# A change to a kernel

A Trainium2 kernel in raw Bass. Each change is traced through the code before it is run; then its result is given, and at the end why.

## The inputs

From the reference program:

~~~python
D_MODEL = 2048
BATCH = 1
SEQ = 256
DEPTH = 1
HEAD_DIM = 128
N_MIX_HEADS = D_MODEL // HEAD_DIM
A_HEADS = N_MIX_HEADS // 4
B_HEADS = (N_MIX_HEADS - A_HEADS) // 2
C_HEADS = N_MIX_HEADS - A_HEADS - B_HEADS
A_DK = HEAD_DIM
A_DV = HEAD_DIM
A_W = A_HEADS * A_DK
B_W = B_HEADS * HEAD_DIM
C_W = C_HEADS * HEAD_DIM
MIX_W = A_W + B_W + C_W
IN_SPLITS = [A_W, A_W, A_W, A_W, B_W, B_W, B_W, B_HEADS, C_W, C_W, C_W]
IN_COLS = sum(IN_SPLITS)
A_CHUNK = 64
B_Q_BLOCK = 128
C_BLOCK = 256
C_TOPK = 3
C_Q_BLOCK = 64
D_FF = 5632
CONV_W = 3
PLE_DIM = 256
EPS = 1e-6
TINY = 1e-30
NEG = -1e30
MIX_WIDTH = D_MODEL
BLOCK = 128
SWA_HEADS = 16
SWA_KV_HEADS = 2
SWA_HEAD_DIM = 64
SWA_GROUP = SWA_HEADS // SWA_KV_HEADS
WINDOW = 128
REL_BUCKETS = 32
REL_MAX_DIST = 128
MLA_HEADS = 8
MLA_Q_RANK = 384
MLA_KV_RANK = 128
MLA_NOPE_DIM = 128
MLA_ROPE_DIM = 64
MLA_V_DIM = 128
MLA_QK_DIM = MLA_NOPE_DIM + MLA_ROPE_DIM
ROPE_THETA = 10000.0
D_FF_2 = 4 * D_MODEL
OFF_SWA_Q = 0
def setup_inputs(seed=0):
    out = dict(first_inputs(seed))
    for name, value in second_inputs(seed + 1).items():
        if name != "x":
            out[name + "_2"] = value
    return out
def setup_inputs(seed=0):
    import zlib
    import numpy as np
    out = dict(_drawn_inputs(seed))
    spreads = {}
    factors = {'attn_norm': 3.946,
     'fox_bf': 4.395,
     'hgrn_onorm': 8.0,
     'fox_qnorm': 8.0,
     'fox_knorm': 8.0,
     'moba_qnorm': 8.0,
     'moba_knorm': 8.0,
     'ffn_norm': 4.233,
     'conv_b': 8.0,
     'ple_norm': 64.0,
     'b_mod_2': 5.096,
     'attn_norm_g_2': 8.0,
     'swa_sinks_2': 200.0,
     'rel_bias_2': 12.301,
     'mla_q_norm_g_2': 31.587,
     'mla_kv_norm_g_2': 38.469,
     'mlp_norm_g_2': 22.836,
     'final_norm_g_2': 21.845}
    for name, (base, spread) in spreads.items():
        noise = np.random.default_rng([zlib.crc32(name.encode()), seed]).standard_normal(out[name].shape)
        drawn = base * np.exp(spread * noise) if base else spread * noise
        out[name] = __import__('jax').numpy.asarray(drawn.astype(out[name].dtype))
    for name, factor in factors.items():
        out[name] = (out[name] * factor).astype(out[name].dtype)
    return out
~~~

## The kernel

This version passes the check below. Parts that the changes do not touch are left out, as marked.

~~~python
from contextlib import ExitStack
import numpy as np
import concourse.bass as bass
from concourse import mybir
F32 = mybir.dt.float32
F32R = mybir.dt.float32r
ACT = mybir.ActivationFunctionType
ALU = mybir.AluOpType
AX = mybir.AxisListType
P = 128
T = 256
DM = 2048
# ... lines 13 to 40 left out
RAW = 4
# ... lines 42 to 53 left out
def stages(*names):
    return {n: i + 1 for i, n in enumerate(names)}
class Counts:
    def __init__(self, eng, **start):
        self.eng, self.n, self.i, self.per = eng, dict(start), None, {}
    def val(self, name, value):
        step = self.per.get(name, 0)
        return value + self.i * step if step else value
    def loop(self, times, body, **per):
        before = dict(self.n)
        with self.eng.Fori(0, times) as i:
            self.i, self.per = i, per
            body()
        up = {k: self.n[k] - before[k] for k in self.n}
        assert all(up[k] == per.get(k, 0) for k in up), (up, per)
        self.i, self.per = None, {}
# ... lines 70 to 77 left out
HA = timed((H_EXP, "exp_nf"), (H_EXP, "lb_exp"), (H_LN, "ln"), (H_SIGQ, "sig_q"),
           *[(H_LV + H_STEP * n + 1, f"exp{m}") for n, m in enumerate(LVL + [128])], (H_GATE, "sig_g"),
           (H_END, "at01"), (H_END + 1, "sq"), (H_END + 2, "rms"))
HV = timed((H_EXP, "lb_d"), (H_LNIN, "ln_in"), (H_SCAN, "w_free_q"), (H_SILUQ, "silu_q"),
           *[(H_LV + H_STEP * n + d, f"{w}{m}") for n, m in enumerate(LVL + [128]) for d, w in ((0, "dec"), (1, "kq"))],
           (H_GATE + 1, "silu_g"), (H_END + 2, "rstd"), (H_END + 4, "done"))
HP = timed(*[(H_LV + H_STEP * n, f"lvl{m}") for n, m in enumerate([0] + LVL + [128])],
           (H_END + 1, "o"), (H_END + 2, "var"), (H_END + 4, "rstd"))
def build(nc, a):
    ctx = ExitStack()
    with ctx:
# ... lines 89 to 91 left out
        def sem(name):
            return ctx.enter_context(nc.semaphore(name))
        raw = at("raw", [P, RAW, 2048], 0)
# ... lines 95 to 104 left out
        tk_a = at("tk_a", [P, 3, T], 140)
        xm = at("xm", [P, KB // 2, 2, T], 144, F32R)
        cum = at("cum", [P, A_H, T], 132)
        gsig = at("gsig", [P, A_H, T], 128)
        sec = at("sec", [P, 37, T], 144)
        xd = at("xd", [P, KB, 2, T + 2], 148, F32R)
        sec2 = at("sec2", [P, U_IN2 + 1, T], 96)
        lat = at("lat", [P, 28, T], 148)
        vlat = at("vlat", [P, 2, MLA_H * HD], 168)
        xlat = at("xlat", [P, 4, 2, T], 136, F32R)
        S0, S1 = 0, 19
        ident = at("ident", [P, P], 181)
        ones = at("ones", [P, P], 181.5)
        dist = at("dist", [P, T], 182)
        causal = at("causal", [P, T], 183)
        par = at("par", [P, NPAR], 184)
        mod = at("mod", [P, 6 * KB], 185.75)
        modp = at("modp", [P, NMOD], 186.25)
        gmod = at("gmod", [P, 2 * KB], 187)
        small = at("small", [P, 64], 187.125)
        stat = lambda J, n: small[:, 8 * (J % 3) + 2 * n:8 * (J % 3) + 2 * n + 2]
        fqt = small[:, 24:24 + 2 * B_H]
        gsc = at("gsc", [P, 2], 187.375)
        T0 = 187.5
        sq = at("sq", [P, 2, 4, T], T0)
        rstd = at("rstd", [P, T + 2], T0 + 9)
        yn = at("yn", [P, 4, T], T0 + 10.25)
        tb = at("tb", [P, 2, T + 2], T0 + 14.5)
        tk = at("tk", [P, 2, T], T0 + 10)
        pin = at("pin", [P, 2, T], T0 + 12)
        crow = at("crow", [KB, P], T0 + 14)
        cexp = at("cexp", [KB, P], T0 + 14.5)
        sqs = at("sqs", [P, 4, T], T0 + 15)
        kk = at("kk", [P, A_H, T], T0)
        kq = at("kq", [P, A_H, T], T0 + 4)
        atd = at("atd", [P, 2, 512], T0 + 8)
        at01 = at("at01", [P, 512], T0 + 12)
        vtok = at("vtok", [P, 2, 512], T0 + 14)
        hmask = at("hmask", [P, 8, P], 128 + 8)
        prob = at("prob", [P, 3, 3 * P], T0)
        probT = at("probT", [P, 2, 3 * P], T0 + 4.5)
        vt = at("vt", [P, 2 * P], T0 + 9)
        vfox = at("vfox", [P, 2, B_H * HD], 144 + 2 * B_H)
        vmoba = at("vmoba", [P, 2, C_H * HD], 144 + 19 + 2 * C_H)
        rtok = small[:, 40:42]
        gtmp = at("gtmp", [B_H, T], T0 + 17)
        fsum = at("fsum", [B_H, T], T0 + 17)
        fkey = at("fkey", [P, T], T0 + 18, F32R)
        hsq = at("hsq", [P, 2, 512], T0)
        hsql = at("hsql", [P, 2, 512], T0 + 6, F32R)
        hsqh = at("hsqh", [P, 2, 512], T0 + 10, F32R)
        hrs = at("hrs", [P, T], T0 + 4)
        hpair = at("hpair", [P, T], T0 + 5, F32R)
        strip = at("strip", [P, 2 * B_H - 1 + P], T0 + 19, F32R)
        apair = at("apair", [P, T], T0 + 1, F32R)
        pick = at("pick", [P, 2 * B_H], T0 + 19.625, F32R)
        hsq4 = at("hsq4", [P, 4, T], 136)
        hvr = at("hvr", [P, 2, T], 142)
        cossin = at("cossin", [P, 2, T], T0 + 17)
        perm = at("perm", [P, 2 * P + MLA_R // 2], T0 + 19)
        rtmp = at("rtmp", [P, 2, T], 98)
        relb = at("relb", [REL + 1, SWA_H], 180.5)
        oneh = at("oneh", [REL + 1, 384], T0 + 12)
        rrow = at("rrow", [SWA_H, 384], T0 + 13.5)
        acc = [[at("acc00", [P, 1024], T0), at("acc01", [P, 1024], T0 + 4)],
               [at("acc10", [P, 1024], T0 + 14), at("acc11", [P, 1024], 176.25)]]
        up = at("up", [P, 2, T], 144)
        yf = at("yf", [P, 2, T], 146)
        hs = at("hs", [P, CH, 2, T], 148, F32R)
        hs2 = [at("hs2a", [P, CH, 2, T], 128, F32R), at("hs2b", [P, CH, 2, T], 64, F32R)]
        y = at("y", [P, KB, T], 96)
        ytok = at("ytok", [P, 2, KB // 2 * P], 128)
        rcol = small[:, 24:26]
        rstd_b = at("rstd_b", [P, T + 2], 146)
        px = at("px", [P, 2, 2, T], 148 + 2 * CH_LAST, F32R)
        hg = at("hg", [P, 2, T + 2], 164)
        cv = at("cv", [P, 2, T], 166.25)
        gel = at("gel", [P, CH, T], 168.25)
        tap_col = lambda n, j, i: par[:, COLS["conv"][0] + 4 * (CH * n + j) + i:COLS["conv"][0] + 4 * (CH * n + j) + i + 1]
        PS = [ctx.enter_context(nc.psum_tensor(f"ps{i}", [P, 512], F32)) for i in range(8)]
# ... lines 185 to 190 stand in the diff
        s_dch = sem("dve_chain")
        s_par, s_p, s_c, s_hm, s_cs, s_cact = map(sem, (
            "params_loaded", "p_loaded", "c_loaded", "hmask_loaded", "cossin_loaded", "c_exp_ready"))
        s_crow, s_cw, s_cb = map(sem, ("c_silu_ready", "c_silu_written", "c_spread"))
        s_x = [sem(f"x_loaded{g}") for g in range(4)]
        s_w0, s_const = sem("first_half_loaded"), sem("constants_loaded")
        s_hc, s_scl, s_tap = sem("low_half_copied"), sem("block_scaled"), sem("last_tap_ready")
        s_ones = sem("ones_ready")
        s_sqr = sem("squares_merged")
        s_w2 = sem("third_half_loaded")
        s_pick, s_fT, s_fq = sem("selectors_ready"), sem("gate_sums_transposed"), sem("gate_sums_by_query")
        s_sh = sem("shift_split")
        s_ch, s_cl = sem("latent_hi_ready"), sem("latent_pair_ready")
        s_sq, s_sqh, s_sqs, s_ssq, s_rms, s_yn, s_yh, s_xs = map(sem, (
            "squares_ready", "squares_halved", "squares_added", "square_sums", "rms_ready", "normed",
            "x_hi_ready", "x_pair_ready"))
        s_ha, s_hv, s_hp = map(sem, ("hgrn_act", "hgrn_dve", "hgrn_pe"))
        s_hsq, s_hss, s_hrms, s_hr, s_hb, s_hn, s_qk = map(sem, (
            "head_squares", "head_square_sums", "head_rms", "head_rstd", "head_rstd_spread",
            "head_normed", "qk_ready"))
        s_hlow = sem("head_squares_low")
        s_accT, s_accx = sem("sums_transposed"), sem("sums_added")
        s_rspread, s_rtok = sem("root_as_columns"), sem("root_by_token_ready")
        s_vT, s_vt, s_fa, s_fv = map(sem, ("v_transposed", "v_tokens", "gate_act", "gate_dve"))
        s_sc, s_lg, s_nm, s_ex, s_pr, s_tr, s_pt, s_pv, s_oe = map(sem, (
            "scores_ready", "scores_taken", "neg_max_ready", "exp_ready", "probs_ready",
            "probs_transposed", "probsT_copied", "pv_ready", "out_taken"))
        s_rl, s_rp, s_rr, s_rw, s_rb = map(sem, (
            "rel_loaded", "rel_rows_psum", "rel_rows_sbuf", "rel_rows_written", "bias_loaded"))
        s_pm, s_kvr = map(sem, ("rope_swapped", "rope_done"))
        s_conv, s_gel, s_hy, s_hh, s_h = map(sem, ("conv_ready", "gelu_ready", "h_ready", "h_hi_ready", "h_pair_ready"))
        s_ps, s_pled = map(sem, ("ple_sigmoid", "ple_added"))
        s_lsq, s_rcol, s_rrow, s_yx = map(sem, ("last_squares", "root_by_token", "root_spread", "x_weighted"))
        s_fin, s_out = map(sem, ("final_ready", "out_stored"))
        s_yT, s_ftok = map(sem, ("first_half_transposed", "first_half_by_token_ready"))
        block = ctx.enter_context(nc.Block())
        cols = lambda name: par[:, COLS[name][0]:COLS[name][0] + COLS[name][1]]
        col = lambda name, k=0: par[:, COLS[name][0] + k:COLS[name][0] + k + 1]
        SH1, SC1, G1, SH2, SC2, G2 = (mod[:, KB * i:KB * (i + 1)] for i in range(6))
        GAIN = {**{n: cols(n) for n in ("attn", "ffn", "ple")}, "attn2": gmod[:, 0:KB], "mlp2": gmod[:, KB:2 * KB]}
        FIRST = {}
        u0 = b0 = 0
        for name, nu, nb in (("A", U_A, 14), ("B", U_B, 16), ("C", U_C, 15), ("out", U_OUT, 16), ("outb", U_OUT, 16),
                             ("ffn1", U_FFN1 - KB // 4, 2 * (D_FF // P) + CH * NC1), ("plep", U_PLEP, 8),
                             ("down1", KB // 4, KB), ("pleg", U_PLEG, 16),
                             ("in2", U_IN2, U_IN2), ("uq", U_UQ, 6), ("ukv", U_UKV, 8),
                             ("out2", U_OUT, 16), ("out2b", U_OUT, 16), ("ffn2", U_FFN2, NC2 * (CH + KB))):
            FIRST[name] = (u0, b0)
            u0 += nu
            b0 += nb
        FIRST["end"] = (u0, b0)
        FREE_AT_END = [(b0 - 4 + n) % 4 for n in range(3)] + [7]
        assert u0 == UNITS
        J_FOX, J_MOBA, J_SWA, J_MLA = 0, B_H, B_H + C_H, B_H + C_H + SWA_H
        J_END = J_MLA + MLA_H
        N_ATTN, N_FFN, N_PLE, N_ATTN2, N_MLP2, N_FINAL = range(6)
        XS = {}
        n = 0
        for name, k in (("attn", 16), ("mix", 16), ("ffn", 16), ("p", 2), ("ple", 16), ("attn2", 16),
                        ("mix2", 16), ("mlp2", 16), ("mlp2n", 16)):
            XS[name] = n
            n += k
        RSTD = {n: rstd_a if n == N_ATTN else rstd_b if n == N_ATTN2 else rstd for n in range(6)}
        def gemm_blocks(kind, h):
            if kind == "full":
                return [(0, [(t, 8 * h + t) for t in range(8)], h == 0, h == 1)]
            if kind == "eight":
                return [(h, [(t, t) for t in range(8)], True, True)]
            if kind == "quad":
                return [(2 * h + b, [(4 * b + k, k) for k in range(4)], True, True) for b in range(2)]
            raise ValueError(kind)
        NBLK = {"full": 1, "eight": 2, "quad": 4}
        XPAIR = [xs[:, k, :, :] for k in range(KB)]
        XFFN = XPAIR[0:8] + [xc[:, k, :, :] for k in range(8)]
        XP = [px[:, k, :, :] for k in range(2)]
        XD = [xd[:, k, :, :] for k in range(KB)]
        XOF = {"attn": XPAIR, "ffn": XFFN, "ple": XPAIR, "attn2": XD, "mlp2": XD}
        SPLIT_COLS = {U_A + U_B - 1: (32, 64), FIRST["in2"][0] + U_IN2 - 1: (64, P)}
        XLAT = [xlat[:, k, :, :] for k in range(4)]
        XMIX = {"out": [xm[:, k, :, :] for k in range(KB // 2)] + XPAIR[8:16], "out2": XPAIR[8:16] + XPAIR[0:8]}
# ... lines 271 to 277 left out
        FIRST_BLOCKS, ENTRY_SUMS = 4, {5: (0, 1), 6: (2,), 7: (3,)}
        MOD_UNIT = 5
        JOB_LAG = 3
        LEVELS = LVL + [128]
        FOX_V, FOX_J, MOBA_N = 8, 13, 2 * U_C - 9
        MIX_AT = 29
        HN_BANK = (4, 5, 7, 6)
        MOBA_J = 1
        REL_AT, VT_AT, LAT, SWA_EARLY = 24, 8, 21, 8
        MLA_J = 2
        SQ_EIGHT, SQ_QUAD, SQ_PLE = 5, 3, 10
        SUMS = lambda n: n + 3 if n else 0
        summed_to = lambda n, i=0: sqs[:, n % 2, :] if n else sqs[:, i, :]
        MERGES = lambda n: 3 * (n - 1) if n else 0
        def share(n, i, first, end):
            i, m = i - first, end - first
            return range(n * i // m, n * (i + 1) // m) if 0 <= i < m else ()
        normed_in = lambda u: share(KB, u, 3, 14)
        LATE_MODS = 18
        POOL_MODS = NMOD - LATE_MODS
        fox_steps = lambda i: share(B_H + JOB_LAG, i, FOX_J, MOBA_N)
        moba_steps = lambda i: share(C_H + JOB_LAG, i, MOBA_J, 2 * U_OUT - 1)
        SWA_STEP = [9, 10, 12, 13, 15, 16, 18, 19, 24, 25, 27, 28, 30, 31, 33, 34, 35, 36, 37]
        swa_steps = lambda i: [s for s, at_half in enumerate(SWA_STEP) if at_half == i]
        mla_steps = lambda i: share(MLA_H + JOB_LAG, i, MLA_J, 2 * U_OUT - 1)
        out_taken = lambda steps, i: [j - JOB_LAG for j in steps(i) if j >= JOB_LAG]
        qt = lambda t: slice(t * P, (t + 1) * P)
        into = lambda j: strip[:, 2 * B_H - 1 - j:2 * B_H - 1 - j + P]
        spread = lambda j: pick[:, j:j + 1].to_broadcast([P, P])
        low_rows = lambda n: slice(32, 32 + n)
        acc_cols = lambda t, first, n: acc[t][first // 1024][:, first % 1024:first % 1024 + n]
        part = lambda t: slice(P * t, P * (2 * t + 1))
        keys = lambda t: P * (t + 1)
        TOK = {}
        for first, n, tile in ((8, A_H, vtok), (U_A + 2 * B_H, B_H, vfox), (U_A + U_B + 2 * C_H, C_H, vmoba)):
            for k in range(4):
                TOK[first + k] = (tile, 0, 512, k, 4)
            for k in range(n - 4):
                TOK[first + 4 + k] = (tile, 512, T, k, 2)
        TOK_BANKS = {512: 2, T: 1}
        assert all(n in (4, 6) for n in (A_H, B_H, C_H))
        def fox_job(h):
            return dict(scores=lambda t: [(sec[:, S0 + h, qt(t)], sec[:, S0 + B_H + h, 0:keys(t)]),
                                          (spread(h), fkey[:, 0:keys(t)])],
                        bias=causal, scale=1.0, slope=None, sink=None, row=lambda t: fqt[:, B_H * t + h:B_H * t + h + 1],
                        v=[vfox[:, q, h * P:(h + 1) * P] for q in range(2)], rows=slice(0, P), out=mix[:, A_H + h, :])
        def moba_job(h):
            return dict(scores=lambda t: [(sec[:, S1 + h, qt(t)], sec[:, S1 + C_H + h, 0:keys(t)])],
                        bias=dist, scale=None, slope=SLOPES[h], sink=None,
                        v=[vmoba[:, q, h * P:(h + 1) * P] for q in range(2)], rows=slice(0, P), out=mix[:, A_H + B_H + h, :])
        SWA_V, SWA_K, SWA_Q, CQ, CKV, KR = 0, (1, U_IN2), (2, 3, 4, 5, 10, 11, 12, 13), 6, 9, 14
        KR_HALF, KEY_ROWS = (KR, U_IN2), (slice(0, MLA_R), slice(MLA_R, P))
        QN, QR, KN, VN = 0, 8, 12, 20
        LATENT_BANKS = [2 if key else 1 for key in KEY_HALVES]
        FIRST_KEY = KEY_HALVES.index(1)
        _dst = [iter([lat[:, o + q:o + q + 2, :].rearrange("p a t -> p (a t)") for o, n in parts for q in range(0, n, 2)])
                for parts in (((QR, 4), (QN, 8)), ((VN, 8), (KN, 8)))]
        assert 168 == 148 + VN
        LATENT_DST = [[next(_dst[key]) for _ in range(1 + key)] for key in KEY_HALVES]
        VALUE_HALF = {n: g for g, n in enumerate([n for n, key in enumerate(KEY_HALVES) if key][0:2])}
        for n, g in VALUE_HALF.items():
            LATENT_DST[n] = [vlat[:, t, 512 * g:512 * (g + 1)] for t in range(2)]
        ROPE = [sec2[:, KR, :]] + [lat[:, QR + q, :] for q in range(4)]
        ROPE_AT = 5
        def swa_job(h):
            r = slice(SWA_D * (h % 2), SWA_D * (h % 2) + SWA_D)
            assert SWA_KV == 2 and 2 * SWA_D == P
            return dict(scores=lambda t: [(sec2[:, SWA_Q[h // 2], qt(t)], sec2[:, SWA_K[h % 2], 0:keys(t)])],
                        bias=tbias[:, h, ::-1], scale=SWA_D ** -0.5, slope=None, sink=col("sink", h),
                        v=[vt[:, qt(q)] for q in range(2)], rows=r, out=mix[r, h // 2, :])
        def mla_job(h):
            return dict(scores=lambda t: [(lat[:, QN + h, qt(t)], lat[:, KN + h, 0:keys(t)]),
                                          (lat[:, QR + h // 2, qt(t)], sec2[:, KR_HALF[h % 2], 0:keys(t)])],
                        bias=causal, scale=(MLA_N + MLA_R) ** -0.5, slope=None, sink=None,
                        v=[vlat[:, q, h * P:(h + 1) * P] for q in range(2)], rows=slice(0, P), out=mix[:, 8 + h, :])
        @block.sync
        def _(sp):
            def load_x(g):
                sp.dma_start(x[:, 4 * g:4 * g + 4, :], a["x"][:, 4 * g:4 * g + 4, :]).then_inc(s_x[g], 16)
            sp.dma_start(par[:, :], a["par"]).then_inc(s_par, 16)
# ... lines 358 to 366 stand in the diff
                sp.dma_start(raw[:, u, :], a["w"][u, :, :]).then_inc(s_raw[u], 16)
            for dst, src in ((ident[:, :], a["ident"]), (dist[:, :], a["dist"]), (causal[:, :], a["causal"])):
                sp.dma_start(dst, src).then_inc(s_const, 16)
            sp.dma_start(hmask[:, :, :], a["hmask"]).then_inc(s_hm, 16)
# ... lines 371 to 384 stand in the diff
                             ytok[:, q, :].rearrange("p (a t) -> p a t", t=T)).then_inc(s_out, 16)
                for k, n in ((8, 4),) if q == 0 else ((12, 2), (14, 2)):
                    sp.wait_ge(s_fin, (k + n) // 2 - 4)
                    sp.dma_start(a["out"][:, k:k + n, :], y[:, k:k + n, :]).then_inc(s_out, 16)
            sp.wait_ge(s_out, 80)
# ... lines 390 to 396 stand in the diff
            pool.dma_start(c_dram, crow[:, :]).then_inc(s_cw, 16)
            pool.wait_ge(s_cw, 16)
            pool.dma_start(cb[:, :], bass.AP(tensor=c_dram.tensor, offset=0, ap=[[0, P], [1, KB * P]])).then_inc(s_cb, 16)
            with pool.Fori(0, POOL_MODS // MOD_SLOTS - 1) as i:
                for n in range(MOD_SLOTS):
                    pool.wait_ge(s_modu, i * MOD_SLOTS + n + 1)
                    pool.dma_start(modraw[:, n:n + 1, :],
                                   a["wmod"][bass.ds(i * MOD_SLOTS + (MOD_SLOTS + n), 1), :, :]
                                   .rearrange("a p n -> p a n")).then_inc(s_modl[n], 16)
            def mod_loads(m0, m1):
                for m in range(m0, m1):
                    pool.wait_ge(s_modu, m - MOD_SLOTS + 1)
                    pool.dma_start(modraw[:, m % MOD_SLOTS, :], a["wmod"][m, :, :]).then_inc(s_modl[m % MOD_SLOTS], 16)
            pool.wait_ge(s_xs, XS["p"] + 2)
            pool.dma_start(relb[:, :], a["rel"]).then_inc(s_rl, 16)
            pool.dma_start(oneh[:, :], a["oneh"]).then_inc(s_rl, 16)
            mod_loads(POOL_MODS, POOL_MODS + MOD_SLOTS)
            pool.wait_ge(s_rr, 1)
            pool.dma_start(rel_dram, rrow[:, :]).then_inc(s_rw, 16)
            pool.wait_ge(s_rw, 16)
            pool.wait_ge(s_used, 2 * FIRST["in2"][0])
            for g in range(4):
                src = bass.AP(tensor=rel_dram.tensor, offset=g * 4 * 384, ap=[[1, P], [384, 4], [1, T]])
                pool.dma_start(tbias[:, 4 * g:4 * g + 4, :], src).then_inc(s_rb, 16)
            mod_loads(POOL_MODS + MOD_SLOTS, POOL_MODS + 2 * MOD_SLOTS)
            pool.wait_ge(s_ssq, SUMS(N_ATTN2 + 1))
            pool.dma_start(cossin[:, :, :], a["cossin"]).then_inc(s_cs, 16)
            pool.dma_start(perm[:, :], a["perm"]).then_inc(s_cs, 16)
            mod_loads(POOL_MODS + 2 * MOD_SLOTS, NMOD)
        @block.tensor
        def _(pe):
            c, low_next = Counts(pe, h=0, b=0, hp=0), [False]
            def high_run(kind, src, half, hh, b, opens):
                hi = wh[:, hh % HS, :]
                pe.wait_ge(s_round, c.val("h", hh + 1))
                for bi, tiles, first, last in gemm_blocks(kind, half):
                    if opens and first and b + bi >= 4:
                        pe.wait_ge(s_evac, c.val("b", b + bi - 3))
                    for n, (t, k) in enumerate(tiles):
                        m = nc.tensor.matmul(PS[(b + bi) % 4][:, :], hi[:, t * P:(t + 1) * P], src[k].rearrange("p a t -> p (a t)"),
                                             start=opens and first and n == 0, stop=last and n == len(tiles) - 1,
                                             skip_group_check=True)
                return m
            def low_run(kind, src, half, hh, b, opens):
                lo = wl[:, hh % HS, :]
                pe.wait_ge(s_split, c.val("h", hh + 1))
                for bi, tiles, first, last in gemm_blocks(kind, half):
                    if opens and first and b + bi >= 4:
                        pe.wait_ge(s_evac, c.val("b", b + bi - 3))
                    for n, (t, k) in enumerate(tiles):
                        m = nc.tensor.matmul(PS[(b + bi) % 4][:, 0:T], lo[:, t * P:(t + 1) * P], src[k][:, 0, :],
                                             start=opens and first and n == 0, stop=last and n == len(tiles) - 1,
                                             skip_group_check=True)
                return m
            def paired_unit(kind, src):
                hh, b = c.n["h"], c.n["b"]
                runs = (low_run, high_run) if low_next[0] else (high_run, low_run)
                for n, run in enumerate(runs):
                    for half in range(2):
                        m = run(kind, src, half, hh + half, b, n == 0)
                        if n == 1:
                            m.then_inc(s_used, 1)
                low_next[0] = not low_next[0]
                c.n["h"] += 2
                c.n["b"] += NBLK[kind]
            def unit(kind, src, xwait=None, between=None, joined=False, split=False, paired=False):
                if paired:
                    paired_unit(kind, src)
                    return
                low_next[0] = False
                for half in range(2):
                    if between:
                        between(half)
                    hh, b = c.n["h"], c.n["b"]
                    pe.wait_ge(s_split if joined or split else s_round, c.val("h", hh + 1))
                    hi, lo = wh[:, hh % HS, :], wl[:, hh % HS, :]
                    for bi, tiles, first, last in gemm_blocks(kind, half):
                        if first and b + bi >= 4:
                            pe.wait_ge(s_evac, c.val("b", b + bi - 3))
                        out = PS[(b + bi) % 4]
                        for n, (t, k) in enumerate(tiles):
# ... lines 478 to 489 left out
                            elif joined:
# ... lines 491 to 496 left out
                        if not joined and not split:
                            pe.wait_ge(s_split, c.val("h", hh + 1))
                            for n, (t, k) in enumerate(tiles):
# ... lines 500 to 504 left out
            def token_unit(u, between):
                tile, at_col, width, e, of = TOK[u]
                ks = 1024 // width
                for half in range(2):
                    between(half)
                    hh, b = c.n["h"], c.n["b"]
                    pe.wait_ge(s_split, hh + 1)
# ... lines 512 to 618 left out
            def first_blocks():
                for h in range(2 * FIRST_BLOCKS):
# ... lines 621 to 625 left out
                    if h:
                        pe.wait_ge(s_split, h + 1)
                    for g in range(2):
# ... lines 629 to 646 left out
                        if h == 0:
                            pe.wait_ge(s_split, 1)
# ... lines 649 to 690 left out
            def down(buf):
                c.n["hp"] += CH
                pe.wait_ge(s_h, c.n["hp"])
                for g in range(4):
# ... lines 695 to 697 left out
                    for e in range(4):
                        hh = c.n["h"]
                        pe.wait_ge(s_split, hh + 1)
# ... lines 701 to 741 left out
            for _ in range(2 * U_PLEP):
                hh, b = c.n["h"], c.n["b"]
                pe.wait_ge(s_split, hh + 1)
# ... lines 745 to 798 left out
            for n in range(2 * (U_UQ + U_UKV)):
# ... lines 800 to 814 left out
                        nc.tensor.matmul(PS[4 + r % 2][:, 0:T], perm[:, 0:P], ROPE[r], start=True, stop=True).then_inc(s_pm, 1)
                if n == FIRST_KEY:
                    pe.wait_ge(s_cl, 4)
                hh, b, nb = c.n["h"], c.n["b"], LATENT_BANKS[n]
                pe.wait_ge(s_split, hh + 1)
                src = XLAT[3:4] if KEY_HALVES[n] else XLAT[0:3]
                for q in range(nb):
                    pe.wait_ge(s_evac, b + q - 3)
                    if n in VALUE_HALF:
                        out, xh, xl = PS[(b + q) % 4], src[0][:, 0, qt(q)], src[0][:, 1, qt(q)]
                        hi, lo = wh[:, hh % HS, 0:512], wl[:, hh % HS, 0:512]
                        nc.tensor.matmul(out[:, :], xh, hi, start=True, stop=False)
                        nc.tensor.matmul(out[:, :], xh, lo, start=False, stop=False)
                        m = nc.tensor.matmul(out[:, :], xl, hi, start=False, stop=True)
                        continue
                    for r in range(2):
                        out = PS[(b + q) % 4][:, r * T:(r + 1) * T]
                        for k, pair in enumerate(src):
                            t = (2 * q + r) * len(src) + k
                            hi, lo = wh[:, hh % HS, t * P:(t + 1) * P], wl[:, hh % HS, t * P:(t + 1) * P]
                            nc.tensor.matmul(out, hi, pair[:, 0, :], start=k == 0, stop=False)
                            nc.tensor.matmul(out, hi, pair[:, 1, :], start=False, stop=False)
                            m = nc.tensor.matmul(out, lo, pair[:, 0, :], start=False, stop=k == len(src) - 1)
                m.then_inc(s_used, 1)
                c.n["h"] += 1
                c.n["b"] += nb
            def mla(i):
                if i == MLA_J:
                    pe.wait_ge(s_evac, FIRST["out2"][1])
                for j in mla_steps(i):
                    if j == 0:
                        pe.wait_ge(s_kvr, len(ROPE))
                    job_step(J_MLA, mla_job, MLA_H, j)
            eights("mix2", XMIX["out2"], mla)
            pe.wait_ge(s_sh, 4)
            ups(XD, name="mlp2", late_sums=N_MLP2, joined=True, paired=False)
            ups(XD, joined=True, paired=False)
            pe.wait_ge(s_xs, XS["mlp2n"] + KB)
            for _ in range(NC2 // 2 - 1):
                for q in range(2):
                    down_rows(hs2[q])
                    ups(XPAIR)
            down_rows(hs2[0])
            c.n["hp"] += CH
            pe.wait_ge(s_h, c.n["hp"])
            def token_sums(src, first, last):
                for t in range(2):
                    m = nc.tensor.matmul(PS[4 + t][:, 0:1], src[:, qt(t)], ones[:, 0:1], start=first, stop=last)
                m.then_inc(s_ssq, 1)
            for u in range(KB // 2):
                unit("eight", hpairs(hs2[1]), paired=u < KB // 2 - 2)
            assert c.n["h"] == 2 * UNITS and c.n["b"] == FIRST["end"][1]
            pe.wait_ge(s_sqs, SUMS(N_FINAL) + 1)
            token_sums(summed_to(N_FINAL), True, False)
            for k in range(4):
                pe.wait_ge(s_lsq, k + 1)
                token_sums(sq[:, 1, (k + 2) % 4, :], False, k == 3)
            def by_token(n):
                t, g = divmod(n, 2)
                for k in range(4):
                    m = nc.tensor.transpose(PS[FREE_AT_END[n]][:, k * P:(k + 1) * P], y[:, 4 * g + k, qt(t)], ident[:, :])
                m.then_inc(s_yT, 1)
            pe.wait_ge(s_yx, KB // 2)
            pe.wait_ge(s_evac, FIRST["end"][1] - 1)
            by_token(0)
            by_token(1)
            pe.wait_ge(s_rcol, 1)
            for t in range(2):
                m = nc.tensor.matmul(PS[6][:, qt(t)], rcol[:, t:t + 1].to_broadcast([P, P]), ident[:, :], start=True, stop=True)
            m.then_inc(s_rrow, 1)
            by_token(2)
            by_token(3)
        @block.scalar
        def _(act):
            c, SCALED_OF = Counts(act, h=0, b=0, t=0, g=0, y=0, k=0, a=0, u=0), []
            def rnd(h):
                if h < 2 * UNITS:
                    u = h // 2
                    if h == 0:
                        act.wait_ge(s_w0, 16)
# ... lines 895 to 904 stand in the diff
                                         ACT.Copy).then_inc(s_round, 1)
            def step(after=None, between=None, first=None, late=None):
                for q in range(2):
                    if first and q == 0:
                        first()
                    rnd(c.n["h"] + LOOK)
                    c.n["h"] += 1
                    if after and q == 0:
                        after()
                    if late and q == 1:
                        late()
                    if between:
                        between(q)
            def half_copy(tmps):
                u = c.n["u"]
                c.n["u"] += 1
                if u in TOK:
                    width, e, of = TOK[u][2:]
                    c.n["b"] += TOK_BANKS[width] if e == of - 1 else 0
                    return
                n = c.n["a"]
                act.wait_ge(s_used, c.val("h", c.n["h"]))
                slots = tmps.shape[1]
                if n >= slots:
                    act.wait_ge(s_scl, SCALED_OF[n - slots] + 1)
                nc.scalar.activation(tmps[:, n % slots, :], PS[c.n["b"] % 4][:, T:2 * T], ACT.Copy).then_inc(s_hc, 1)
                SCALED_OF.append(c.n["t"])
                c.n["a"] += 1
                c.n["t"] += 1
                c.n["b"] += 1
            low_half = lambda: half_copy(tk)
            low_half_a = lambda: half_copy(tk_a)
            def steps(n):
                for _ in range(n):
                    step()
            def latent_take(n):
                b, q = FIRST["uq"][1] + sum(LATENT_BANKS[:n]), LATENT_BANKS[n] - 1
                act.wait_ge(s_used, c.n["h"])
                act.wait_ge(s_evac, b + q)
                nc.scalar.activation(LATENT_DST[n][q], PS[(b + q) % 4][:, :], ACT.Copy).then_inc(s_evac, 1)
            def squares(n, g):
                if n == 0 and g >= 2:
                    act.wait_ge(s_sqs, g - 1)
                elif g >= 2:
                    act.wait_ge(s_sqr, MERGES(n) + g - 1)
                elif n:
                    act.wait_ge(s_sqs, SUMS(n))
                nc.scalar.activation(sq[:, g % 2, :, :], x[:, 4 * g:4 * g + 4, :], ACT.Square).then_inc(s_sq, 1)
            def early_squares(n, i, first, every, ready):
                g, r = divmod(i - first, every)
                if r == 0 and 0 <= g < 3:
                    ready(g)
                    squares(n, g)
            def root_table():
                nc.scalar.activation(small[:, 36:37], col("eps"), ACT.Sqrt)
            def root(n):
                act.wait_ge(s_ssq, SUMS(n + 1))
                nc.scalar.activation(RSTD[n][:, 0:T], PS[4][:, 0:T], ACT.Sqrt, scale=1.0 / DM, bias=col("eps")).then_inc(s_rms, 1)
            def hi_x(name, ks):
                for k in ks:
                    nc.scalar.activation(XOF[name][k][:, 0, 0:T], x[:, k, :], ACT.Copy, scale=GAIN[name][:, k:k + 1]
                                         ).then_inc(s_yh, 1)
            def shift_hi(n, shift):
                act.wait_ge(s_mod, n + 1)
                nc.scalar.activation(xd[:, :, 0, T:T + 2], shift.unsqueeze(2).to_broadcast([P, KB, 2]), ACT.Copy
                                     ).then_inc(s_sh, 1)
            def hi_normed(ks):
                for k in ks:
                    act.wait_ge(s_yn, k + 1)
                    nc.scalar.activation(xs[:, k, 0, :], yn[:, k % 4, :], ACT.Identity, bias=SH2[:, k:k + 1]
                                         ).then_inc(s_yh, 1)
            def his(phase, dsts, srcs):
                act.wait_ge(s_used, 2 * FIRST[phase][0])
                for d, s in zip(dsts, srcs):
                    nc.scalar.activation(d[:, 0, :], s, ACT.Copy).then_inc(s_yh, 1)
            def add_bias(phase, j, dst, fn=ACT.Identity):
                act.wait_ge(s_scl, SCALED[phase] + j + 1)
                nc.scalar.activation(dst, tb[:, j % 2, 0:T], fn, bias=tb[:, j % 2, T:T + 1]).then_inc(s_evac, 1)
            def head_norm(m, s0, i):
                if 0 <= i < 3:
# ... lines 985 to 1156 left out
            def gates(n=CH, first=None, after=None, rooted=None):
                for j in range(n):
                    if j == 0:
                        step(first=first, after=after)
                    elif rooted is not None and j == 1:
                        step(first=low_half)
                    elif rooted is not None and j == 2:
# ... lines 1164 to 1346 left out
        def _(dve):
# ... lines 1348 to 1353 left out
            def sub(h):
                if h < 2 * UNITS:
                    dve.wait_ge(s_round, c.val("h", h + 1))
                    if h // 2 in SPLIT_COLS:
                        o, e = SPLIT_COLS[h // 2]
                        high = wh[:, h % HS, :].rearrange("p (k c) -> p k c", c=P)[:, :, o:e]
                        full = raw[:, (h // 2) % RAW, (h % 2) * 1024:(h % 2 + 1) * 1024].rearrange("p (k c) -> p k c", c=P)
                        nc.vector.tensor_tensor(high, full[:, :, o:e], high.bitcast(F32), ALU.subtract).then_inc(s_split, 1)
                        return
                    nc.vector.tensor_tensor(wl[:, h % HS, :], raw[:, (h // 2) % RAW, (h % 2) * 1024:(h % 2 + 1) * 1024],
                                            wh[:, h % HS, :].bitcast(F32), ALU.subtract).then_inc(s_split, 1)
# ... lines 1365 to 1542 left out
            def job_step(j0, make, n, j):
                if j < n:
# ... lines 1545 to 1548 left out
                    for t in range(2):
# ... lines 1550 to 1552 left out
                        elif d["slope"] is None:
# ... lines 1554 to 2049 left out
def kernel(**inputs):
# ... lines 2051 to 2131 left out
    for h, key in enumerate(KEY_HALVES):
# ... lines 2133 to 2200 left out
~~~

## The check

Each version is built for the chip and then run in the instruction-level simulator with its race detector on. The run must end, and the outputs must be finite and agree with the reference within bounds. A version can fail by a data race, a semaphore race, a deadlock, NaN or inf, wrong values, a read of memory that it has not written, or a refusal by the build. The simulator fills memory that was never written with NaN and refuses most reads of bytes that still belong to an earlier tile. The race detector takes semaphore waits and drains, with what follows from them, as order. Queue order serves between TensorE's matmuls and transposes, except in the row-tile case below; on another engine it does not order a compute instruction's write after an earlier compute instruction's read, whatever the distance. It also counts as data races, when nothing orders them, two engines on one PSUM bank and 32-partition quadrant, reads included; two matmuls from different row tiles of one tiling mode into one bank and quadrant; and two Pool instructions in which different Q7 cores both read or both write the same 16 partitions, the cores being counted from each operand's start partition. A wait on an engine's compute instruction covers its earlier compute instructions. Most reads of SBUF or PSUM bytes last written under another tensor's name are refused, padding included.

## Change 1, to the kernel above

~~~diff
--- before.py
+++ after.py
@@ -185,6 +185,7 @@
         rel_dram = nc.dram_tensor("rel_rows", [SWA_H, 384], F32, kind="Internal").ap()
         c_dram = nc.dram_tensor("c_silu", [KB, P], F32, kind="Internal").ap()
         s_raw = [sem(f"raw_loaded{i}") for i in range(RAW)]
+        s_second = [sem(f"second_half_loaded{i}") for i in range(RAW)]
         s_round, s_split, s_used, s_evac = map(sem, ("hi_rounded", "lo_ready", "half_used", "block_taken"))
         s_modl = [sem(f"mod_loaded{i}") for i in range(MOD_SLOTS)]
         s_modu, s_mod = sem("mod_used"), sem("mod_ready")
@@ -358,9 +359,9 @@
             load_x(0)
             sp.dma_start(raw[:, 0, 0:1024], a["w"][0, :, 0:1024]).then_inc(s_w0, 16)
             load_x(1)
-            sp.dma_start(raw[:, 0, 1024:2048], a["w"][0, :, 1024:2048]).then_inc(s_raw[0], 16)
+            sp.dma_start(raw[:, 0, 1024:2048], a["w"][0, :, 1024:2048]).then_inc(s_second[0], 16)
             sp.dma_start(raw[:, 1, 0:1024], a["w"][1, :, 0:1024]).then_inc(s_w2, 16)
-            sp.dma_start(raw[:, 1, 1024:2048], a["w"][1, :, 1024:2048]).then_inc(s_raw[1], 16)
+            sp.dma_start(raw[:, 1, 1024:2048], a["w"][1, :, 1024:2048]).then_inc(s_second[1], 16)
             load_x(2)
             load_x(3)
             for u in range(2, RAW):
@@ -371,14 +372,16 @@
             rounds, rest = divmod(UNITS - RAW, RAW)
             with sp.Fori(0, rounds) as i:
                 for r in range(RAW):
-                    sp.wait_ge(s_split, i * (2 * RAW) + 2 * r + 2)
-                    sp.dma_start(raw[:, r:r + 1, :],
-                                 a["w"][bass.ds(i * RAW + (RAW + r), 1), :, :].rearrange("a p n -> p a n")
-                                 ).then_inc(s_raw[r], 16)
+                    for q, loaded in enumerate((s_raw, s_second)):
+                        sp.wait_ge(s_split, i * (2 * RAW) + 2 * r + q + 1)
+                        sp.dma_start(raw[:, r:r + 1, 1024 * q:1024 * (q + 1)],
+                                     a["w"][bass.ds(i * RAW + (RAW + r), 1), :, 1024 * q:1024 * (q + 1)]
+                                     .rearrange("a p n -> p a n")).then_inc(loaded[r], 16)
             for r in range(rest):
                 u = RAW * (rounds + 1) + r
-                sp.wait_ge(s_split, 2 * (u - RAW) + 2)
-                sp.dma_start(raw[:, r, :], a["w"][u, :, :]).then_inc(s_raw[r], 16)
+                for q, loaded in enumerate((s_raw, s_second)):
+                    sp.wait_ge(s_split, 2 * (u - RAW) + q + 1)
+                    sp.dma_start(raw[:, r, 1024 * q:1024 * (q + 1)], a["w"][u, :, 1024 * q:1024 * (q + 1)]).then_inc(loaded[r], 16)
             for q in range(2):
                 sp.wait_ge(s_ftok, 2 * q + 2)
                 sp.dma_start(a["out"][:, 4 * q:4 * q + 4, :],
@@ -390,7 +393,7 @@
         @block.gpsimd
         def _(pool):
             pool.dma_start(crow[:, :], a["c"]).then_inc(s_c, 16)
-            pool.wait_ge(s_raw[1], 16)
+            pool.wait_ge(s_second[1], 16)
             for n in range(MOD_SLOTS):
                 pool.dma_start(modraw[:, n, :], a["wmod"][n, :, :]).then_inc(s_modl[n], 16)
             pool.wait_ge(s_crow, 1)
@@ -895,10 +898,11 @@
                     elif h == 2:
                         act.wait_ge(s_w2, 16)
                     elif h in (1, 3):
-                        act.wait_ge(s_raw[u], 16)
+                        act.wait_ge(s_second[u], 16)
                     elif h % 2 == 0:
-                        v = 16 * (u // RAW + 1)
-                        act.wait_ge(s_raw[u % RAW], v + c.i * (c.per["h"] * 16 // (2 * RAW)) if c.per else v)
+                        act.wait_ge(s_raw[u % RAW], 16 * (u // RAW + (u % RAW >= 2)))
+                    elif u >= RAW:
+                        act.wait_ge(s_second[u % RAW], 16 * (u // RAW + (u % RAW < 2)))
                     if h >= HS:
                         act.wait_ge(s_used, c.val("h", h - HS + 1))
                     nc.scalar.activation(wh[:, h % HS, :], raw[:, u % RAW, (h % 2) * 1024:(h % 2 + 1) * 1024],
~~~

### Trace

1. Hunks in order.
- Semaphores: adds `s_second`, RAW = 4 entries, `second_half_loaded0..3`.
- SP start: the second halves of units 0 and 1 now increment `s_second[0]` and `s_second[1]`, not `s_raw[0]` and `s_raw[1]`.
- SP loop: each unit load of `raw[:, r, :]` becomes two loads of 1024 columns. Each has its own `s_split` wait; half 0 increments `s_raw[r]`, half 1 increments `s_second[r]`.
- SP remainder: the same split with static numbers.
- Pool: the wait before the first `modraw` loads moves from `s_raw[1]` to `s_second[1]`.
- ScalarE `rnd`: halves 1 and 3 wait on `s_second[u]`. Later even halves wait on `s_raw` with a new count, later odd halves on `s_second`. The `c.i`/`c.per` term is gone.

2. New semaphores. The printed lists hold roughly a hundred plus MOD_SLOTS, so four more stay far below the 256 per core. None is an alias of an older name.

3. Start-up loads, as writers.
- Unit 0: half 0 gives `s_w0` 16, half 1 gives `s_second[0]` 16. `s_raw[0]` stays 0.
- Unit 1: `s_w2` 16, `s_second[1]` 16. `s_raw[1]` stays 0.
- Units 2 and 3: one load each of the whole slot, `s_raw[2]` and `s_raw[3]` 16. `s_second[2]` and `s_second[3]` stay 0.

4. `rnd` over the first trips.
- h=0 waits `s_w0`, h=1 waits `s_second[0]` ≥ 16, h=2 waits `s_w2`, h=3 waits `s_second[1]` ≥ 16. Each names the load of exactly its 1024 columns.
- h=4 (u=2): 16·(0+1) = 16 on `s_raw[2]`, the whole unit.
- h=5: `u >= RAW` is false, so there is no wait. Is half 1 of unit 2 covered? It came in the same DMA that h=4 waited for on the same engine, with the full 16, which means that all its data had landed. Units 2 and 3 are closed by that.

5. `rnd` from unit 4 on.
- h=8 (u=4, slot 0): `s_raw[0]` ≥ 16·(1+0) = 16. The first increment of `s_raw[0]` is now unit 4's half 0, so 16 is right.
- h=9: `s_second[0]` ≥ 16·(1+1) = 32: 16 from unit 0 and 16 from unit 4.
- h=12 (u=6, slot 2): `s_raw[2]` ≥ 32: 16 from unit 2 and 16 from unit 6.
- h=13: `s_second[2]` ≥ 16·(1+0) = 16, its first increment.
- Middle, u=41 (slot 1, u//RAW=10): `s_raw[1]` ≥ 160; units 5, 9, ..., 41 are ten loads. `s_second[1]` ≥ 176; unit 1 and those ten make eleven.
- Last: the remainder units continue the same count, one load per half, so the formulas hold to UNITS−1. `if h < 2 * UNITS` stops further waits, so no wait asks for a load that is never issued.

6. Overwriting a slot. For i=0, r=0, q=0 SP waits `s_split` ≥ 1 and writes columns 0:1024 of slot 0. Who still reads them?
- VectorE's `sub(0)` reads `raw` half 0 and increments `s_split` on completion to 1.
- ScalarE's round of half 0 reads the same bytes. `sub(0)` began after `dve.wait_ge(s_round, ... h + 1)`, so this read is ordered too.
- For q=1 the wait is 2, after `sub(1)`. For i=3, r=2, q=1 it is 24+4+1+1 = 30; that is half 29 of unit 14, the occupant that unit 18 replaces.
- The remainder form gives 2(u−4)+q+1, the same half.

7. Does the `SPLIT_COLS` branch read across halves? It slices `raw[:, ..., (h % 2) * 1024:(h % 2 + 1) * 1024]`, only its own half, and increments `s_split` once. The earlier release of half 0 takes nothing from it.

8. Semaphore sharing. The Trainium skill's DMA page warns that two DMAs in flight on one semaphore can meet a wait early. Could `s_raw[0]` have two? Unit 8's half 0 is issued at `s_split` ≥ 9. That needs `sub(8)`, which needs round 8, which needs `s_raw[0]` ≥ 16. So unit 4's load is finished. For `s_second[0]`, unit 4's load needs `s_split` ≥ 2, behind round 1 and its wait of 16; unit 8's needs `s_split` ≥ 10, behind round 9 and its wait of 32. For `s_second[2]` the first load is unit 6's and the next needs `s_split` ≥ 14, behind round 13. Each semaphore has one load in flight. The two halves of one unit are on different semaphores, so their completion order does not matter.

9. Progress. SP's waits rise by one: 1, 2, 3, ... up to the old final value. Each was implied by the old wait for the unit's second half, so no load is issued later than it was with respect to `s_split`. ScalarE's odd wait is for a load that SP issues once `sub(h − 8)` is done. Before the change, the even half h − 1 already needed the whole unit's load, which hung on that same value. No cycle is added.

10. Pool wait. `s_second[1]` reaches 16 from the start-up load of unit 1, the very DMA that `s_raw[1]` ≥ 16 stood for. Leaving the old name would have meant waiting for unit 5, but the name was changed along with it.

11. Operands. `raw[:, r:r+1, 1024*q:1024*(q+1)]` is [128, 1, 1024], and the source after the rearrange is the same. The last dim is contiguous, with 4 KiB rows of fp32. Dim 0 is the partition. Descriptor counts are small. The plain copy without cast fits the SP queue.

12. The dropped loop term. `Counts.loop` would run a body with `c.i`, and the old even wait added `c.i * (c.per["h"] * 16 // (2 * RAW))`. If ScalarE calls `rnd` inside such a loop, the new constant wait would be enough only for the first trip, and trip two could read `raw` before its load landed: a data race. The printed ScalarE lines contain no `c.loop` call. Several helpers (`add_bias`, `latent_take`, the `s_scl` wait in `half_copy`) use plain counts, and TensorE's printed long phases are Python `range` loops with `hh + 1` waits. ScalarE's remaining phase bodies are left out; no fault can be read from the printed lines.

13. Other readers of `s_raw`. The printed ones are SP's loads and `rnd`. VectorE reaches `raw` through `s_round`. Omitted VectorE and TensorE lines cannot be checked.

14. Weighing. The riskiest new access is the early load into half 0 of a slot while half 1 is still being used; `sp.wait_ge(s_split, i * (2 * RAW) + 2 * r + q + 1)` with VectorE's `s_round` wait closes it. The counts with `>= 2` and `< 2` match the uneven start-up. The residual risk is an unseen ScalarE hardware loop around `rnd`, which would show as a data race. The forecast is a pass.

Verdict before the run: it passes the check (chance of passing: 88 in 100).

### Result

The version passed the check. It also gave the right result on a Trainium2 chip.

## Why change 1 passed

A near version failed with a semaphore race:

~~~text
SemaphoreRace: Activation (I-15611) waits for semaphore $100 raw_loaded0 >= 16, which can be met by SP (I-142) (incremented it to 16) and also by SP (I-171) (incremented it to 32): on hardware the wait may pass after either.
~~~

From that version to this one:

~~~diff
--- before.py
+++ after.py
@@ -360,7 +360,7 @@
             sp.dma_start(raw[:, 0, 0:1024], a["w"][0, :, 0:1024]).then_inc(s_w0, 16)
             load_x(1)
-            sp.dma_start(raw[:, 0, 1024:2048], a["w"][0, :, 1024:2048]).then_inc(s_raw[0], 16)
+            sp.dma_start(raw[:, 0, 1024:2048], a["w"][0, :, 1024:2048]).then_inc(s_second[0], 16)
             sp.dma_start(raw[:, 1, 0:1024], a["w"][1, :, 0:1024]).then_inc(s_w2, 16)
-            sp.dma_start(raw[:, 1, 1024:2048], a["w"][1, :, 1024:2048]).then_inc(s_raw[1], 16)
+            sp.dma_start(raw[:, 1, 1024:2048], a["w"][1, :, 1024:2048]).then_inc(s_second[1], 16)
             load_x(2)
             load_x(3)
@@ -394,5 +394,5 @@
         def _(pool):
             pool.dma_start(crow[:, :], a["c"]).then_inc(s_c, 16)
-            pool.wait_ge(s_raw[1], 16)
+            pool.wait_ge(s_second[1], 16)
             for n in range(MOD_SLOTS):
                 pool.dma_start(modraw[:, n, :], a["wmod"][n, :, :]).then_inc(s_modl[n], 16)
@@ -899,9 +899,9 @@
                         act.wait_ge(s_w2, 16)
                     elif h in (1, 3):
-                        act.wait_ge(s_raw[u], 16)
+                        act.wait_ge(s_second[u], 16)
                     elif h % 2 == 0:
-                        act.wait_ge(s_raw[u % RAW], 16 * (u // RAW + 1))
+                        act.wait_ge(s_raw[u % RAW], 16 * (u // RAW + (u % RAW >= 2)))
                     elif u >= RAW:
-                        act.wait_ge(s_second[u % RAW], 16 * (u // RAW))
+                        act.wait_ge(s_second[u % RAW], 16 * (u // RAW + (u % RAW < 2)))
                     if h >= HS:
                         act.wait_ge(s_used, c.val("h", h - HS + 1))
~~~

The easiest place to break is the reuse of a slot's semaphore now that half 0 of the next unit is loaded after only one split. Unit 4's half 0 is issued at `s_split` ≥ 1, so it needs `sub(0)` but not round 1.

In the near version, unit 0's second half and unit 4's first half both incremented `s_raw[0]`. The wait for h=1, `act.wait_ge(s_raw[u], 16)`, could then be met by either. The message reports this: SP (I-142) to 16 and SP (I-171) to 32; the first two increments of `s_raw[0]` in that version are those two loads. Slot 1 had the same form: unit 5's half 0 needs `s_split` ≥ 3, not round 3. The Pool wait on `s_raw[1]` had the same two sources.

Here both second halves use `s_second`, and h=1 and h=3 wait there. The next `s_second[0]` load needs `s_split` ≥ 2, so it follows `sub(1)` and round 1. `s_raw[0]` now starts with unit 4, and unit 8 increments it only after `s_split` ≥ 9, behind round 8's wait for 16. The counts follow with `(u % RAW >= 2)` and `(u % RAW < 2)`.

The deciding rule comes from the message: a wait must not be open to an increment it did not count that is ordered neither after the wait nor after the increments it counted. The Trainium skill's DMA page gives the hardware reason: two DMAs in flight on one semaphore can fill the count before the first has fully landed.

The trace in hindsight. The forecast was right. Step 8 decided it: with the halves on separate semaphores, unit 4's `s_second[0]` load is behind round 1 and unit 8's `s_raw[0]` load is behind round 8. Steps 3 to 5 give the counts; 16, 32, 160 and 176 recount correctly. Step 8 works out only `s_raw[0]`, `s_second[0]` and `s_second[2]`. The whole-unit case closes likewise: unit 6's half 0 needs `s_split` ≥ 5, behind round 4's wait for 16 on `s_raw[2]`. Steps 12 and 13 rested on left-out lines; the pass shows that no loop around `rnd` or unseen reader failed the check.

To carry over. When one load per slot is split into two with separate release waits, check for each semaphore, start-up loads included, that its next increment is ordered after the wait for the previous one or after the previous one itself, and recount waits where the start-up loads differ.
